# A change to a kernel

A Trainium2 kernel in Tile. Each change is traced through the code before it is run; then its result is given, and at the end why.

## The inputs

From the reference program:

~~~python
D_MODEL = 1024
BATCH = 1
SEQ = 256
DEPTH = 1
CHUNK = 64
N_MEM = 256
SB_HEADS = 8
SB_HEAD_DIM = 64
SB_WIDTH = SB_HEADS * SB_HEAD_DIM
SB_BLOCK = 128
CONV_CH = 256
CONV_WIDTH = 31
SSM_CH = 256
SSM_GROUP = 16
SSM_GROUPS = SSM_CH // SSM_GROUP
SSM_STATE = 64
MIX_WIDTH = SB_WIDTH + CONV_CH + SSM_CH
IN_PROJ = 3 * SB_WIDTH + 2 * CONV_CH + SSM_CH
XA_HEADS = 4
XA_HEAD_DIM = D_MODEL // XA_HEADS
XA_WIDTH = XA_HEADS * XA_HEAD_DIM
FFN_HIDDEN = ((int(math.ceil(8 * D_MODEL / 3)) + 255) // 256) * 256
EPS = 1e-6
DEPTH_2 = 2
GRID_W = 64
QBLOCK = 128
NORM_EPS = 1e-6
ROPE_THETA = 10000.0
NEG_INF = -1e30
MLA_HEADS = 8
MLA_Q_RANK = 384
MLA_KV_RANK = 256
MLA_NOPE = 64
MLA_ROPE = 32
MLA_V = 64
DIL_PAIRS = ((128, 1), (512, 4), (2048, 16))
DIL_HALF = 64
DIL_SLOTS = 4
DIL_GROUPS = len(DIL_PAIRS)
DIL_HEADS = DIL_SLOTS * DIL_GROUPS
DIL_HEAD_DIM = 64
GQA_HEADS = 16
GQA_KV_HEADS = 4
GQA_HEAD_DIM = 64
FFN_HIDDEN_2 = -(-8 * D_MODEL // (3 * 256)) * 256
def setup_inputs(seed=0):
    out = dict(first_inputs(seed))
    for name, value in second_inputs(seed + 1).items():
        if name != "x":
            out[name + "_2"] = value
    return out
def setup_inputs(seed=0):
    import zlib
    import numpy as np
    out = dict(_drawn_inputs(seed))
    spreads = {}
    factors = {'norm_mix_g': 2.799,
     'sb_q_norm_g': 8.0,
     'sb_k_norm_g': 8.0,
     'conv_ln_g': 5.487,
     'conv_ln_b': 5.408,
     'ssm_lam_re': 8.0,
     'branch_norm_g': 3.388,
     'norm_xa_g': 8.0,
     'norm_mem_g': 8.0,
     'xa_q_norm_g': 8.0,
     'xa_k_norm_g': 8.0,
     'norm_ffn_g': 4.391,
     'mix_norm_ab_2': 8.0,
     'mla_q_norm_2': 8.0,
     'mla_kv_norm_2': 8.0,
     'mix_norm_c_2': 8.0,
     'gqa_q_norm_2': 8.0,
     'gqa_k_norm_2': 8.0,
     'ffn_norm_2': 3.854,
     'final_norm_2': 2.837}
    for name, (base, spread) in spreads.items():
        noise = np.random.default_rng([zlib.crc32(name.encode()), seed]).standard_normal(out[name].shape)
        drawn = base * np.exp(spread * noise) if base else spread * noise
        out[name] = __import__('jax').numpy.asarray(drawn.astype(out[name].dtype))
    for name, factor in factors.items():
        out[name] = (out[name] * factor).astype(out[name].dtype)
    return out
~~~

## The kernel

This version passes the check below. Parts that the changes do not touch are left out, as marked.

~~~python
import math
from contextlib import ExitStack
import numpy as np
import concourse.bass as bass
import concourse.tile as tile
from concourse import mybir
from concourse._compat import with_exitstack
F32 = mybir.dt.float32
F32R = mybir.dt.float32r
I32 = mybir.dt.int32
AF = mybir.ActivationFunctionType
OP = mybir.AluOpType
# ... lines 13 to 16 left out
S = 256
# ... lines 18 to 129 left out
def block_kernel(ctx, tc, a, out, plan=None, made=None):
    nc = tc.nc
    V, A, G, T = nc.vector, nc.scalar, nc.gpsimd, nc.tensor
# ... lines 133 to 135 left out
    class PS:
# ... lines 137 to 139 left out
        wide, turn_t = False, 0
    def banks(c, mm=2, tr=2):
        PS.pool, PS.mm, PS.tr = pool("ps", c, bufs=1, space=PSUM), mm, tr
# ... lines 143 to 149 left out
    def C(n):
        o, w = CK[n]
        return ck[:, o:o + w]
    def P(n):
        o, w = PK[n]
        if PK_A <= o < PK_B:
            return PB.tile[:, o - PK_A:o - PK_A + w]
        o -= PK_B - PK_A if o >= PK_B else 0
        return pk[:, o:o + w]
    ident = C("ident")
# ... lines 160 to 166 left out
    class W:
        emitted, taken, gone = [], 0, 0
        step, last, freed = 0, -9, {}
    wp = pool("wp", bufs=1)
    def psum(tag, shape=(128, 512), bufs=2):
        return PS.pool.tile(list(shape), F32, name=tag, tag=tag, bufs=bufs)
    def acc():
        return psum("mm", bufs=PS.mm)
# ... lines 175 to 178 left out
        G.tensor_tensor(y, v, mhalf.to_broadcast([128, n]), op=OP.pow)
# ... lines 180 to 192 left out
    def emit(spec):
        key, r0, nk, cols, n, gain, eng = spec
# ... lines 195 to 199 left out
        for c0, cn, src in cols:
            nc.sync.dma_start(s3[:, :, c0:c0 + cn],
                              w[r0 * 128:(r0 + nk) * 128, src:src + cn].rearrange("(k p) n -> p k n", p=128))
        if gain is None:
            f = nk * n
            A.copy(hi[:, :f], st[:, :f])
            e.tensor_tensor(lo[:, :f], st[:, :f], hi[:, :f], op=OP.subtract)
        else:
            for k in range(nk):
                g = P(gain)[:, r0 + k:r0 + k + 1]
                A.activation(h3[:, k, :], s3[:, k, :], AF.Copy, scale=g)
                V.scalar_tensor_tensor(l3[:, k, :], s3[:, k, :], g, h3[:, k, :], op0=OP.mult, op1=OP.subtract)
        W.emitted.append((len(W.emitted), h3, l3))
    def wfree(piece):
        W.freed[piece[0]] = W.step
        while W.gone in W.freed:
            W.gone += 1
    def wahead(wait=4):
        n = len(W.emitted)
        if plan is not None and n < len(plan) and n - W.gone < RING and (n < RING or W.step - W.freed[n - RING] >= wait):
            emit(plan[n])
            W.last = W.step
    class BG:
        run, busy = [], False
    def beside(gen, rate):
        b = [gen, rate, 0.0]
        BG.run.append(b)
        return b
    def advance(b):
        if next(b[0], BG) is BG:
            BG.run.remove(b)
    def join(*bs):
        while any(b in BG.run for b in bs):
            for b in bs:
                if b in BG.run:
                    advance(b)
    def wtick():
        W.step += 1
        if W.step - W.last >= 3:
# ... lines 239 to 248 left out
    def wpiece(key, r0, nk, cols, n, gain=None, eng="V"):
        spec = (key, r0, nk, tuple(cols), n, gain, eng)
        if made is not None:
            made.append(spec)
        if W.taken == len(W.emitted):
            assert W.taken - W.gone < RING
            assert plan is None or plan[W.taken] == spec
            emit(spec)
            W.last = W.step
        assert plan is None or plan[W.taken] == spec
        W.taken += 1
        return W.emitted[W.taken - 1]
    def wpieces(key, k0, nk, c0, n, gain=None, engs="V"):
        per = max(1, PIECE // n)
        for i, k in enumerate(range(0, nk, per)):
            m = min(per, nk - k)
            yield k, m, wpiece(key, k0 + k, m, [(0, n, c0)], n, gain, engs[i % len(engs)])
# ... lines 266 to 271 left out
    def mm3(dst, xh, xl, wh, wl, first, last):
        T.matmul(dst, xh, wh, start=first, stop=False)
        T.matmul(dst, xh, wl, start=False, stop=False)
        T.matmul(dst, xl, wh, start=False, stop=last)
# ... lines 276 to 280 left out
    def tcols(t):
        return slice(t * 128, (t + 1) * 128)
    def acc2(n):
        PS.turn += 1
        if PS.spare and PS.turn % 2:
            return [scores(), scores()]
        return [acc(), acc()]
    def both(pieces, late):
        held = []
        for x in pieces:
            yield 0, x, False
            if late:
                held.append(x)
            else:
                yield 1, x, True
        for x in held:
            yield 1, x, True
    def proj_steps(xt, key, nk, chunks, evac, gain=None, engs="V", late=False):
        for ci, (c0, n) in enumerate(chunks):
            d = acc2(n)
            for t, (k, m, pc), last in both(wpieces(key, 0, nk, c0, n, gain, engs), late and ci == 0):
                for i in range(m):
                    mm3(d[t][:, :n], xt[0][:, k + i, tcols(t)], xt[1][:, k + i, tcols(t)],
                        pc[1][:, i, :], pc[2][:, i, :], k + i == 0, k + i == nk - 1)
                    yield
                if k + m == nk:
                    evac(t, ci, d[t][:, :n])
                if last:
                    wfree(pc)
# ... lines 310 to 321 left out
    def xt_tiles():
        NX.place ^= 1
        h = xtp.tile([128, 8, S], F32R, name="xh", tag=f"xh{NX.place}")
        l = xtp.tile([128, 8, S], F32R, name="xl", tag=f"xl{NX.place}")
        return h, l
    def put_T(xt, t, src, nk, dst_view=None, k0=0, gain=None):
        for k in range(0, nk, 4):
            m = min(4, nk - k)
            PS.turn_t += 1
            p = psum("z") if PS.wide and PS.turn_t % 3 else psum("tr", bufs=PS.tr)
            p3 = p.rearrange("p (k c) -> p k c", c=128)[:, :m, :]
            for i in range(m):
                T.transpose(p3[:, i, :], src[:, (k + i) * 128:(k + i + 1) * 128], ident)
            if gain is not None:
                for i in range(m):
                    h, l = (x[:, k0 + k + i, tcols(t)] for x in xt)
                    g = gain[:, k + i:k + i + 1]
                    A.activation(h, p3[:, i, :], AF.Copy, scale=g)
                    V.scalar_tensor_tensor(l, p3[:, i, :], g, h, op0=OP.mult, op1=OP.subtract)
            elif dst_view is None:
                h, l = (x[:, k0 + k:k0 + k + m, tcols(t)] for x in xt)
                A.copy(h, p3)
                V.tensor_tensor(l, p3, h, op=OP.subtract)
            else:
                h, l = (dst_view(x[:, k0 + k:k0 + k + m, :], t) for x in xt)
                pv = p3.rearrange("p k (l r) -> p k l r", r=4)
                A.copy(h, pv)
                V.tensor_tensor(l, pv, h, op=OP.subtract)
    def perm_view(x, t):
        return x.rearrange("p k (r l) -> p k l r", l=64)[:, :, 32 * t:32 * t + 32, :]
    class NX:
        xt, r, place = None, None, 1
    def row_done(t):
        if t == 0:
            NX.xt, NX.r = xt_tiles(), []
        xt = NX.xt
        defer(2 if t == 0 else 3, lambda: put_T(xt, t, xres[:, t, :], 8))
        NX.r.append(row_rstd(xres[:, t, :], D))
    def out_steps(xt, key, k0, nk, gain=None, done=None, engs="V"):
        def part(d, t, n, k, m, pc):
            for i in range(m):
                x = [y[:, k0 + k + i, tcols(t)] for y in xt]
                mm3(d, *x, pc[1][:, i, :], pc[2][:, i, :], k + i == 0, k + i == nk - 1)
                yield
# ... lines 366 to 371 stand in the diff
                for n in range(2):
                    d = acc()
                    if t == 0:
                        held[n] = []
                    for j, pcs in enumerate(held[n] if t else wpieces(key, k0, nk, n * 512, 512, gain, engs)):
                        if t == 0:
                            held[n].append(pcs)
                        yield from part(d, t, n, *pcs)
                        if t:
                            wfree(pcs[2])
                    add(d, t, n)
                done(t)
            return
        for n in range(2):
            d = [acc(), acc()]
            for k, m, pc in wpieces(key, k0, nk, n * 512, 512, gain, engs):
                for t in range(2):
                    yield from part(d[t], t, n, k, m, pc)
                    if k + m == nk:
                        add(d[t], t, n)
                wfree(pc)
    def add_out(*args, **kw):
        for _ in out_steps(*args, **kw):
            pass
    def head256(d, r, out3, t, ci):
        ss = sm.tile([128, 2], F32, name="ss2")
        for h in range(2):
            A.activation(junk[:, :256], d[:, h * 256:h * 256 + 256], AF.Square, scale=r, accum_out=ss[:, h:h + 1])
        rh = rstd_of(ss, 2, 256)
        V.tensor_scalar(rh, rh, r, None, op0=OP.mult)
        for h in range(2):
            A.activation(out3[:, h * 256:h * 256 + 256], d[:, h * 256:h * 256 + 256], AF.Copy, scale=rh[:, h:h + 1])
    def ffn(w_in, w_out, gain, done=None, half_done=None, midway=None):
        with ExitStack() as ctx_:
            fp = pool("ffn", ctx_, bufs=1)
            xt, r = NX.xt, NX.r
            od = [[psum("at", bufs=4) for _ in range(2)] for _ in range(2)]
            NJ = HID // 256
            hT = {}
            def first(j):
                hh = fp.tile([128, 2, S], F32R, name="hh", bufs=4)
                hl = fp.tile([128, 2, S], F32R, name="hl", bufs=4)
                ds = [acc(), acc()]
                pieces = ((k, wpiece(w_in, k, 2, [(0, 256, j * 256), (256, 256, HID + j * 256)], 512, gain))
                          for k in (0, 2, 4, 6))
                for t, (k, pc), last in both(pieces, j == 0):
                    d = ds[t]
                    for i in range(2):
                        mm3(d, xt[0][:, k + i, tcols(t)], xt[1][:, k + i, tcols(t)], pc[1][:, i, :], pc[2][:, i, :],
                            k + i == 0, k + i == 7)
                    if k == 6:
                        sg = fp.tile([128, 256], F32, name="sg", bufs=3)
                        A.activation(sg, d[:, :256], AF.Silu, scale=r[t])
# ... lines 425 to 427 left out
                    if last:
                        wfree(pc)
                hT[j] = (hh, hl)
            def turn(t, hu, hh, hl):
                p = psum("tr", bufs=PS.tr)
                p3 = p.rearrange("p (k c) -> p k c", c=128)[:, :2, :]
                for i in range(2):
                    T.transpose(p3[:, i, :], hu[:, i * 128:(i + 1) * 128], ident)
                A.copy(hh[:, :, tcols(t)], p3)
                V.tensor_tensor(hl[:, :, tcols(t)], p3, hh[:, :, tcols(t)], op=OP.subtract)
            def second(j, i, pc, t, cs=(0, 1)):
                hh, hl = hT[j]
                for n in cs:
                    ns = slice(n * 512, n * 512 + 512)
                    mm3(od[t][n], hh[:, i, tcols(t)], hl[:, i, tcols(t)], pc[1][:, 0, ns], pc[2][:, 0, ns],
                        j == 0 and i == 0, j == NJ - 1 and i == 1)
            def out_piece(j, i):
                return wpiece(w_out, 2 * j + i, 1, [(0, 1024, 0)], 1024)
            TAIL = 2
            for j in range(NJ):
# ... lines 448 to 450 left out
                if 1 <= j <= NJ - TAIL:
                    for i in range(2):
                        pc = out_piece(j - 1, i)
                        for t in range(2):
                            second(j - 1, i, pc, t)
                        wfree(pc)
            ws = {}
            for t in range(2):
                halves = ((0,), (1,)) if half_done and t else ((0, 1),)
                for cs in halves:
                    for j in range(NJ - TAIL, NJ):
                        if j == NJ - 1:
                            settle()
                        for i in range(2):
# ... lines 465 to 467 left out
                            if t and cs is halves[-1]:
                                wfree(ws[j, i])
                    for n in cs:
                        c = slice(n * 512, n * 512 + 512)
                        V.tensor_tensor(xres[:, t, c], xres[:, t, c], od[t][n], op=OP.add)
                        if half_done:
                            half_done(t, n)
                if done:
                    done(t)
# ... lines 477 to 483 left out
    kx = kvp.tile([128, 8, S], F32, name="kx")
    vx = kvp.tile([128, 2, D], F32, name="vx")
    with ExitStack() as c1:
# ... lines 487 to 489 left out
        p1 = pool("p1", c1, bufs=1)
        ce = ExitStack()
        pe = pool("pe", ce, bufs=1)
        xin = p1.tile([128, 2, D], F32, name="xin", tag="g8")
# ... lines 494 to 498 left out
        PB.tile = p1.tile([128, PK_B - PK_A], F32, name="pb")
# ... lines 500 to 503 left out
        def t8(n, w=8, dt=F32):
            return p1.tile([128, w], dt, name=n)
        def chan_major(c0, n, evac):
            ds = [acc() for _ in range(n // 256)]
            for k, m, pc in wpieces("w_in", 0, 8, c0, n, "norm_mix_g"):
                for i in range(n // 128):
                    d = ds[i // 2][:, i % 2 * S:i % 2 * S + S]
                    cs = slice(i * 128, (i + 1) * 128)
                    for q in range(m):
                        kk = k + q
                        h, l = (x[:, q, cs] for x in pc[1:])
                        T.matmul(d, h, xt[0][:, kk, :], start=kk == 0 and i % 2 == 0, stop=False, skip_group_check=True)
                        T.matmul(d, h, xt[1][:, kk, :], start=False, stop=False, skip_group_check=True)
                        T.matmul(d, l, xt[0][:, kk, :], start=False, stop=kk == 7, skip_group_check=True)
                        if q % 2:
                            wtick()
                    if k + m == 8:
                        evac(i, d)
                wfree(pc)
        uT = p1.tile([128, 2, S], F32, name="uT")
        ud = {}
        chan_major(2048, 256, ud.__setitem__)
        nc.sync.dma_start(ck[:, 128:], a["ck"][:, 128:])
        nc.sync.dma_start(PB.tile, a["pk"][:, PK_A:PK_B])
        nc.sync.dma_start(pk[:, PK_A:], a["pk"][:, PK_B:])
# ... lines 529 to 535 stand in the diff
        for i in range(2):
            V.tensor_tensor(uT[:, i, :], ud[i], rb, op=OP.mult)
        def exp8(x, n):
            big = 12582912.0
            x1, kf, r, p = (t8(n + s) for s in "xkrp")
            V.tensor_scalar(x1, x, -87.0, 88.0, op0=OP.max, op1=OP.min)
            V.tensor_scalar(kf, x1, 1.4426950408889634, big + 127.0, op0=OP.mult, op1=OP.add)
            V.tensor_scalar(p, kf, big + 127.0, None, op0=OP.subtract)
            yield
            V.scalar_tensor_tensor(r, p, -0.693359375, x1, op0=OP.mult, op1=OP.add)
            V.scalar_tensor_tensor(r, p, 2.12194440e-4, r, op0=OP.mult, op1=OP.add)
            V.tensor_scalar(kf.bitcast(I32), kf.bitcast(I32), 23, None, op0=OP.logical_shift_left)
            yield
            cs = [1.0 / 5040, 1.0 / 720, 1.0 / 120, 1.0 / 24, 1.0 / 6, 0.5, 1.0]
            V.tensor_scalar(p, r, cs[0], None, op0=OP.mult)
            for n_, cf in enumerate(cs[1:]):
                if n_ == 3:
                    yield
                V.scalar_tensor_tensor(p, p, cf, r, op0=OP.add, op1=OP.mult)
            V.scalar_tensor_tensor(p, p, 1.0, kf, op0=OP.add, op1=OP.mult)
# ... lines 556 to 558 left out
        def parameters():
            lr, li = P("lam_re"), P("lam_im")
            dt = yield from exp8(P("log_dt"), "ed")
            lrd = t8("lrd")
            V.tensor_tensor(lrd, lr, dt, op=OP.mult)
            mag = yield from exp8(lrd, "em")
# ... lines 565 to 569 left out
            V.tensor_scalar(nr[:, 0:8], th[:, 0:8], 1.0 / math.pi, big, op0=OP.mult, op1=OP.add)
            V.tensor_scalar(nr[:, 0:8], nr[:, 0:8], big, None, op0=OP.subtract)
            V.tensor_scalar(nr[:, 8:16], th[:, 0:8], 1.0 / math.pi, 0.5, op0=OP.mult, op1=OP.add)
            V.tensor_scalar(nr[:, 8:16], nr[:, 8:16], big, big, op0=OP.add, op1=OP.subtract)
# ... lines 574 to 576 left out
            for cc in (c1_, c2_, math.pi - c1_ - c2_):
                V.scalar_tensor_tensor(th, nr, -cc, th, op0=OP.mult, op1=OP.add)
            V.tensor_scalar(th[:, 8:16], th[:, 8:16], math.pi / 2, None, op0=OP.add)
            yield
            V.tensor_scalar(sg, nr, 0.5, big, op0=OP.mult, op1=OP.add)
# ... lines 582 to 584 left out
            V.tensor_scalar(sg, sg, -8.0, 1.0, op0=OP.mult, op1=OP.add)
# ... lines 586 to 589 left out
            for f_ in cf[1:]:
                V.scalar_tensor_tensor(sc, sc, f_, r2, op0=OP.add, op1=OP.mult)
            V.scalar_tensor_tensor(sc, sc, 1.0, th, op0=OP.add, op1=OP.mult)
# ... lines 593 to 597 left out
            V.tensor_scalar(ar, ar, -1.0, None, op0=OP.add)
# ... lines 599 to 602 left out
            V.tensor_tensor(den, den, t0, op=OP.add)
# ... lines 604 to 607 left out
            V.tensor_tensor(fr, fr, t0, op=OP.add)
# ... lines 609 to 614 left out
            b3 = [P(n).rearrange("p (i c) -> p i c", c=16) for n in ("b_re", "b_im")]
            frb, fib = (x[:, :, None].to_broadcast([128, 8, 16]) for x in (fr, fi))
            for im in range(2):
# ... lines 618 to 622 left out
                bd = pe.tile([128, 8, 32], F32, name=f"bd{im}")
                V.memset(bd, 0.0)
                for h in range(2):
                    pp = slice(64 * h, 64 * h + 64)
                    V.tensor_tensor(bd[pp, :, 16 * h:16 * h + 16], m1[pp], m2[pp], op=OP.add if im else OP.subtract)
                yield
                p = psum("tr", bufs=PS.tr)
                for hf in range(2):
                    T.transpose(p[:, hf * 128:hf * 128 + 128], bd[:, 4 * hf:4 * hf + 4, :].rearrange("p i c -> p (i c)"), ident)
                bt = p1.tile([128, 2, 128], F32, name=f"bT{im}")
                A.copy(bt, p[:, :256].rearrange("p (h c) -> p h c", c=128))
                SS.bT.append(bt)
            SS.mag = mag
            ph = SS.ph = p1.tile([128, 2, 8, 129], F32, name="ph")
# ... lines 637 to 641 left out
            for lv in range(7):
                n = 1 << lv
                for o in range(0, n, 32):
                    w = min(n, 32)
                    src, dst = ph[:, :, :, 1 + o:1 + o + w], ph[:, :, :, 1 + n + o:1 + n + o + w]
                    q = [pe.tile([128, 2, 8, w], F32, name=f"cq{w}", tag=f"cq{w}_{x}", bufs=1) for x in range(2)]
                    for x in range(2):
                        V.tensor_tensor(q[x], src, ph[:, x, :, n:n + 1][:, None].to_broadcast([128, 2, 8, w]), op=OP.mult)
# ... lines 650 to 652 left out
                    V.tensor_tensor(dst[:, 1], q[0][:, 1], q[1][:, 0], op=OP.add)
# ... lines 654 to 656 left out
        ab = p1.tile([128, 2, S], F32, name="ab", tag="ab")
        hc = p1.tile([128, 2, S + 30], F32, name="hc")
        V.memset(hc[:, :, 0:30], 0.0)
        gate = []
        def evac_ab(i, d):
            if i < 2:
                V.tensor_tensor(ab[:, i, :], d, rb, op=OP.mult)
            else:
                s = p1.tile([128, S], F32, name="cg", tag="t1k", bufs=3)
# ... lines 666 to 668 left out
                V.tensor_tensor(hc[:, i - 2, 30:], s, ab[:, i - 2, :], op=OP.mult)
# ... lines 670 to 678 left out
        vs = p1.tile([128, 2, 512], F32, name="vs")
        qkT = p1.tile([128, 2, 4, S], F32, name="qkT")
        gqk = t8("gqk", 1)
        V.scalar_tensor_tensor(gqk, P("sb_q"), 0.125, P("sb_k"), op0=OP.mult, op1=OP.mult)
        def evac_qkv(t, ci, d):
            if ci == 2:
                A.activation(vs[:, t, :], d, AF.Copy, scale=rx[t])
                return
            qk = p1.tile([128, 512], F32, name="qk", tag="t2k", bufs=3)
            sq = p1.tile([128, 512], F32, name="sq", tag="t2k", bufs=3)
            A.activation(sq, d, AF.Square, scale=rx[t])
            ss = sm.tile([128, 8], F32, name="ss8")
            V.tensor_reduce(ss, sq.rearrange("p (h d) -> p h d", d=64), axis=AX.X, op=OP.add)
# ... lines 692 to 696 left out
        def turn_qk(t, ci, qk):
            p = psum("tr", bufs=PS.tr)
            p3 = p.rearrange("p (k c) -> p k c", c=128)
            for i in range(4):
                T.transpose(p3[:, i, :], qk[:, i * 128:(i + 1) * 128], ident)
            if ci == 0:
                A.activation(qkT[:, 0, :, tcols(t)], p3, AF.Copy, scale=gqk)
            else:
                A.copy(qkT[:, 1, :, tcols(t)], p3)
        def qkv_chunk(c):
            proj(xt, "w_in", 8, [(c * 512, 512)], lambda t, ci, d: evac_qkv(t, c, d), "norm_mix_g")
        mk_r = p1.tile([128, 128], F32R, name="mk_r")
        V.tensor_copy(mk_r, C("maskneg"))
        id_r = p1.tile([128, 128], F32R, name="id_r")
        V.tensor_copy(id_r, ident)
        mix = p1.tile([128, 2, D], F32, name="mix", tag="g8")
        ob = mix[:, :, 0:512]
        def branch(t, d, c0, n):
            r = row_rstd(d, n)
            A.activation(mix[:, t, c0:c0 + n], d, AF.Copy, scale=r)
# ... lines 717 to 719 left out
        def heads():
            zs, es, ws = {}, {}, {}
            def front(h):
                pr = slice(64 * (h % 2), 64 * (h % 2) + 64)
                qT, kT = qkT[pr, 0, h // 2, :], qkT[pr, 1, h // 2, :]
                z = zs[h] = psum("z")
                T.matmul(z[:, 0:256], kT[:, 0:128], qT, start=True, stop=False, skip_group_check=True)
                T.matmul(z[:, 256:384], kT[:, 128:256], qT[:, 128:256], start=False, stop=False, skip_group_check=True)
                T.matmul(z[:, 0:128], id_r, mk_r, start=False, stop=True, skip_group_check=True)
                T.matmul(z[:, 256:384], id_r, mk_r, start=False, stop=True, skip_group_check=True)
                e1 = es[h] = LP.pool.tile([128, 384], F32, name="e1", bufs=2)
                A.activation(e1, z[:, :384], AF.Abs)
                A.activation(e1, e1, AF.Exp, scale=-1.0)
                A.activation(e1, e1, AF.Ln, bias=1.0)
                V.scalar_tensor_tensor(e1, z[:, :384], 0.0, e1, op0=OP.max, op1=OP.add)
            def middle(h):
                z, e1 = zs[h], es[h]
                T.matmul(z[:, 0:384], C("negU"), e1, start=False, stop=False, skip_group_check=True)
                T.matmul(z[:, 128:256], C("neg1"), e1[:, 256:384], start=False, stop=True, skip_group_check=True)
                w = ws[h] = LP.pool.tile([128, 384], F32, name="w", bufs=2)
                A.activation(w, z[:, :384], AF.Exp)
            def back(h):
                w = ws[h]
                if h % 4 == 0:
                    hold["o"] = psum("o", bufs=1)
                o = hold["o"].rearrange("p (t h d) -> p t h d", t=2, d=64)
                hs = slice(h * 64, h * 64 + 64)
                T.matmul(o[:, 0, h % 4, :], w[:, 0:128], vs[:, 0, hs], start=True, stop=True, skip_group_check=True)
                T.matmul(o[:, 1, h % 4, :], w[:, 128:256], vs[:, 0, hs], start=True, stop=False, skip_group_check=True)
                T.matmul(o[:, 1, h % 4, :], w[:, 256:384], vs[:, 1, hs], start=False, stop=True, skip_group_check=True)
                if h % 4 == 3:
                    A.copy(ob[:, :, (h - 3) * 64:(h + 1) * 64], hold["o"].rearrange("p (t c) -> p t c", t=2))
            for h in range(9):
                if h < 8:
                    front(h)
                yield
                yield
                if h:
                    back(h - 1)
                yield
                yield
# ... lines 761 to 794 stand in the diff
            cT.extend(LP.pool.tile([128, 2, S], F32R, name="cT" + x, tag="sp" + x) for x in "hl")
            for t in range(2):
# ... lines 797 to 804 stand in the diff
                mv = sm.tile([128, 2], F32, name="mv")
                V.bn_aggr(mv, bs)
                va = sm.tile([128, 1], F32, name="va")
                V.tensor_scalar(va, mv[:, 1:2], 1.0, EPS, op0=OP.mult, op1=OP.add)
                r = rsqrt(va, 1)
                yield
                yield
                ln = p1.tile([128, 256], F32, name="ln", tag="t1k", bufs=3)
                V.tensor_scalar(ln, cvt[:, t, :], mv[:, 0:1], r, op0=OP.subtract, op1=OP.mult)
                yield
                yield
                yield
                p = psum("tr", bufs=PS.tr)
                for i in range(2):
                    T.transpose(p[:, i * 128:i * 128 + 128], ln[:, i * 128:i * 128 + 128], ident)
                yield
                sl = p1.tile([128, 2, 128], F32, name="sl", tag="t1k", bufs=3)
                e2 = p1.tile([128, 2, 128], F32, name="e2", tag="t1k", bufs=3)
                for i in range(2):
                    V.tensor_scalar(sl[:, i, :], p[:, i * 128:i * 128 + 128], P("ln_g")[:, i:i + 1],
                                    P("ln_b")[:, i:i + 1], op0=OP.mult, op1=OP.add)
# ... lines 826 to 829 left out
                A.copy(cT[0][:, :, tcols(t)], sl)
                V.tensor_tensor(cT[1][:, :, tcols(t)], sl, cT[0][:, :, tcols(t)], op=OP.subtract)
        def conv_end():
            proj(cT, "conv_pw2_w", 2, [(0, 256)], lambda t, ci, d: branch(t, d, 512, 256))
        def smooth_step(o, x):
            A.activation(o, x, AF.Abs)
            A.activation(o, o, AF.Exp, scale=-1.0)
# ... lines 837 to 839 left out
        yT = p1.tile([128, 2, S], F32, name="yT")
        c3 = [P(n).rearrange("p (i c) -> p i c", c=32) for n in ("c_re", "c_im")]
        def scan():
            def tmp(n):
                return LP.pool.tile([128, 2, 2, S], F32, name=n, bufs=1)
            tail = []
            for q in range(4):
# ... lines 847 to 849 left out
                for i in range(2):
                    j = (2 * q + i) % 4
                    bu = pss.tile([128, 512], F32, name="bu")
                    for im in range(2):
                        T.matmul(bu[:, im * S:im * S + S], SS.bT[im][32 * j:32 * j + 32, hf, :],
# ... lines 855 to 863 left out
                V.tensor_tensor(v[:, :, 0], m1[:, :, 0], m2[:, :, 1], op=OP.add)
# ... lines 865 to 868 left out
                for c in range(2):
                    for i in range(2):
                        m = SS.mag[:, 2 * q + i:2 * q + i + 1].to_broadcast([128, 128])
                        for x in range(2):
                            vv = v[:, i, x, c * 128:c * 128 + 128]
                            V.tensor_tensor_scan(vv, m, vv, ini[:, i, x:x + 1] if c else 0.0, op0=OP.mult, op1=OP.add)
                        yield
                    if c == 0:
# ... lines 877 to 881 left out
                        V.tensor_tensor(ini[:, :, 1], u1[:, 0, :, 1], u1[:, 1, :, 0], op=OP.add)
                        yield
                for i in range(2):
                    for eng, m, f in ((V, m1, f4[0]), (G, m2, f4[1])):
                        eng.tensor_tensor(m[:, i].rearrange("p x (c t) -> p (x c) t", c=2),
# ... lines 887 to 892 left out
                def outputs(q=q, hf=hf, v=v):
# ... lines 894 to 896 left out
                    for i in range(2):
                        j = (2 * q + i) % 4
                        for x in range(2):
                            T.matmul(yp[32 * j:32 * j + 32, :S], c3[x][:, 2 * q + i, :],
                                     v[:, i, x, :], start=x == 0, stop=x == 1,
                                     skip_group_check=True, tile_position=(0, 32 * j))
                    if q % 2:
                        V.scalar_tensor_tensor(yT[:, hf, :], uT[:, hf, :], P("ssm_d")[:, hf:hf + 1], yp[:, :S],
                                               op0=OP.mult, op1=OP.add)
# ... lines 906 to 909 left out
        def evac_glu(t, ci, d):
            s = p1.tile([128, 256], F32, name="gs", tag="t1k", bufs=3)
# ... lines 912 to 914 left out
        def ssm_end():
            yh, yl = (LP.pool.tile([128, 2, S], F32R, name="y" + x, tag="sp" + x) for x in "hl")
            A.copy(yh, yT)
# ... lines 918 to 920 left out
        V.scalar_tensor_tensor(gx, P("xa_q"), 0.0625, P("xa_k"), op0=OP.mult, op1=OP.mult)
        def evac_k(t, ci, d):
            kt = p1.tile([128, 512], F32, name="kt", tag="t2k", bufs=3)
            head256(d, rm[t], kt, t, ci)
            defer(6, lambda: turn_kt(t, ci, kt))
        def turn_kt(t, ci, kt):
            p = psum("tr", bufs=PS.tr)
            p3 = p.rearrange("p (k c) -> p k c", c=128)
            for i in range(4):
                T.transpose(p3[:, i, :], kt[:, i * 128:i * 128 + 128], ident)
            for i in range(4):
                A.activation(kx[:, ci * 4 + i, tcols(t)], p3[:, i, :], AF.Copy, scale=gx[:, i % 2:i % 2 + 1])
        def k_chunk(c, e):
            proj(mt, "xa_wk", 8, [(c * 512, 512)], lambda t, ci, d: evac_k(t, c, d), "norm_mem_g", e)
        def v_chunk(c, e):
            proj(mt, "xa_wv", 8, [(c * 512, 512)],
                 lambda t, ci, d: A.activation(vx[:, t, c * 512:c * 512 + 512], d, AF.Copy, scale=rm[t]), "norm_mem_g", e)
        def sb_end():
            for t in range(2):
                branch(t, ob[:, t, :], 0, 512)
        def mix_T():
            PS.wide = True
            xv = a["x"][0].rearrange("(l r) d -> r l d", r=4)
            for r in range(4):
                nc.sync.dma_start(xres[64 * (r % 2):64 * (r % 2) + 64, r // 2, :], xv[r])
            xt = xt_tiles()
            for t in range(2):
                put_T(xt, t, mix[:, t, :], 8, perm_view)
            return xt
        bp = beside(parameters(), 1.3)
        chan_major(1536, 512, evac_ab)
        pre = A.preload_act_table_set("natural_log_exp_and_others")
        follow(pre, gate[-1])
# ... lines 954 to 960 stand in the diff
        settle()
# ... lines 962 to 975 stand in the diff
        join(bh, bc)
        sb_end()
        conv_end()
        join(bs)
        ssm_end()
        g = proj_steps(mt, "xa_wv", 8, [(512, 512)],
                       lambda t, ci, d: A.activation(vx[:, t, 512:], d, AF.Copy, scale=rm[t]), "norm_mem_g")
        take(g, 10)
# ... lines 984 to 991 stand in the diff
        banks(ctx)
    def dump(tag):
        if False:
            settle()
            store(xres)
            return True
        return False
    def store(y):
        ov = out[0].rearrange("(l r) d -> r l d", r=4)
        for r in range(4):
            nc.sync.dma_start(ov[r], y[64 * (r % 2):64 * (r % 2) + 64, r // 2, :])
    if dump("mix"):
        ckvx.close()
        return
    def attend(pp, sc, n, heads, v, o_evac, d, nm=None, dv=64, qs=None, copy=V.tensor_copy):
        w = n // heads
        if nm is None:
            nm = sm.tile([128, heads], F32, name="nm", tag=f"nm{heads}")
            V.tensor_reduce(nm, sc.rearrange("p (h w) -> p h w", h=heads), axis=AX.X, op=OP.max, negate=True)
        if qs is not None:
            V.tensor_tensor(nm, nm, qs, op=OP.mult)
        pr = pp.tile([128, n], F32, name="pr", tag="pr", bufs=PS.nb)
        su = sm.tile([128, heads], F32, name="su", tag=f"su{heads}")
        for h in range(heads):
            A.activation(pr[:, h * w:h * w + w], sc[:, h * w:h * w + w], AF.Exp, bias=nm[:, h:h + 1],
                         scale=1.0 if qs is None else qs[:, h:h + 1], accum_out=su[:, h:h + 1])
        rc = sm.tile([128, heads], F32, name="rc", tag=f"rc{heads}")
        V.reciprocal(rc, su)
        def second():
            p = psum("tr", bufs=PS.tr)
            nb = n // 128
            p3 = p.rearrange("p (k c) -> p k c", c=128)
            for i in range(nb):
                T.transpose(p3[:, i, :], pr[:, i * 128:i * 128 + 128], ident)
            pT = pp.tile([128, 4, 128], F32, name="pT", tag="pTh", bufs=PS.nb - 1)
            copy(pT[:, :nb, :], p3[:, :nb, :])
            per = nb // heads
            for h in range(heads):
                for kt in range(per):
                    T.matmul(d[:, h * dv:h * dv + dv], pT[:, h * per + kt, :], v(h, kt), start=kt == 0, stop=kt == per - 1)
            o_evac(d, rc)
        return second
    def attend_T(pp, sc, pv, qs=None):
        nm = sm.tile([128, 2], F32, name="nm", tag="nm2")
        V.tensor_reduce(nm, sc.rearrange("p (h w) -> p h w", h=2), axis=AX.X, op=OP.max, negate=True)
        if qs is not None:
            V.tensor_tensor(nm, nm, qs, op=OP.mult)
        pr = pp.tile([128, 2, 256], F32, name="pr", tag="pr", bufs=PS.nb)
        su = sm.tile([128, 2], F32, name="su", tag="su2")
        for h in range(2):
            A.activation(pr[:, h], sc[:, h * 256:h * 256 + 256], AF.Exp, bias=nm[:, h:h + 1],
                         scale=1.0 if qs is None else qs[:, h:h + 1], accum_out=su[:, h:h + 1])
# ... lines 1044 to 1047 left out
        def second():
            p = psum("tr", bufs=PS.tr)
            for kt in range(2):
                for h in range(2):
                    T.transpose(p[:, kt * 256 + h * 128:kt * 256 + h * 128 + 128], pr[:, h, kt * 128:kt * 128 + 128], ident)
            ph = pp.tile([128, 2, 256], F32R, name="pTh", tag="pTh", bufs=PS.nb - 1)
            pl = pp.tile([128, 2, 256], F32R, name="pTl", tag="pTl", bufs=2)
            p3 = p.rearrange("p (k c) -> p k c", k=2)
            A.copy(ph, p3)
# ... lines 1057 to 1059 left out
    def pv_T(d, v, ph, pl, first=True, last=True):
        for kt in range(2):
            vh, vl = v(kt)
            for i, (x, y) in enumerate(((vh, ph), (vl, ph), (vh, pl))):
                T.matmul(d, x, y[:, kt, :], start=first and kt == 0 and i == 0, stop=last and kt == 1 and i == 2,
                         skip_group_check=True)
# ... lines 1066 to 1072 left out
    with ExitStack() as c2:
        p2 = pool("p2", c2, bufs=1)
        PS.nb = 3
        xt, r = NX.xt, NX.r
        qx, kh, vh = ([p2.tile([128, 2048], F32R, name=n + e) for e in "hl"] for n in ("qx", "kxs", "vxs"))
        for src, dst in ((kx, kh), (vx, vh)):
            for h in range(2):
                c = slice(h * 1024, h * 1024 + 1024)
                s = src.rearrange("p a b -> p (a b)")[:, c]
                A.copy(dst[0][:, c], s)
                G.tensor_tensor(dst[1][:, c], s, dst[0][:, c], op=OP.subtract)
        qx, kh = ([x.rearrange("p (k c) -> p k c", c=S) for x in y] for y in (qx, kh))
        vh = [x.rearrange("p (t c) -> p t c", t=2) for x in vh]
        qs = p2.tile([128, 4, 2], F32, name="qs")
        def evac_q(t, ci, d):
# ... lines 1088 to 1090 left out
            for h in range(2):
                A.activation(junk[:, :256], qt[:, h * 256:h * 256 + 256], AF.Square, scale=r[t], accum_out=ss[:, h:h + 1])
            V.tensor_scalar(qs[:, 2 * ci:2 * ci + 2, t], rstd_of(ss, 2, 256), r[t], None, op0=OP.mult)
            defer(2, lambda: turn_q(t, ci, qt))
        def turn_q(t, ci, qt):
            p = psum("tr", bufs=PS.tr)
            p3 = p.rearrange("p (k c) -> p k c", c=128)
            for i in range(4):
                T.transpose(p3[:, i, :], qt[:, i * 128:i * 128 + 128], ident)
            h, l = (x[:, 4 * ci:4 * ci + 4, tcols(t)] for x in qx)
            A.copy(h, p3)
# ... lines 1102 to 1105 left out
        def tile_x(h):
            sc_ = scores()
            for t in range(2):
                for dk in range(2):
                    mm3(sc_[:, t * 256:t * 256 + 256], *(x[:, 2 * h + dk, tcols(t)] for x in qx),
                        *(x[:, 2 * h + dk, :] for x in kh), dk == 0, dk == 1)
            def pv(ph, pl):
# ... lines 1113 to 1117 left out
                A.copy(o, d3)
# ... lines 1119 to 1130 left out
        add_out(oxt, "xa_wo", 4, 4, None, row_done)
# ... lines 1132 to 1135 left out
    ffn("ffn_w_in", "ffn_w_out", "norm_ffn_g", row_done)
    if dump("ffn"):
        return
    with ExitStack() as c3_:
        p3_ = pool("p3", c3_, bufs=1)
        c3e = ExitStack()
        PS.nb = 3
        PS.spare = True
# ... lines 1144 to 1153 left out
        cos = C("mla_cos").rearrange("p (t f) -> p t f", t=2)
# ... lines 1155 to 1248 left out
        PS.spare = False
# ... lines 1250 to 1302 left out
        PS.nb = 4
        PS.spare = True
# ... lines 1305 to 1364 left out
        PS.spare = False
# ... lines 1366 to 1429 left out
def stream_order(arrays):
    import concourse.bacc as _bacc
    nc = _bacc.Bacc("TRN2", target_bir_lowering=False, num_devices=1)
    args = {n[3:-5]: nc.dram_tensor(n, v.shape, mybir.dt.from_np(v.dtype), kind="ExternalInput").ap()
# ... lines 1434 to 1439 left out
def kernel(**inputs):
# ... lines 1441 to 1444 left out
    for name, v in host_arrays(inputs).items():
        arrays[f"in_{name}_dram"] = v
        args[name] = nc.dram_tensor(f"in_{name}_dram", v.shape, mybir.dt.from_np(v.dtype), kind="ExternalInput").ap()
# ... lines 1448 to 1452 left out
~~~

## The check

Each version is built for the chip and then run in the instruction-level simulator with its race detector on. The run must end, and the outputs must be finite and agree with the reference within bounds. A version can fail by a data race, a semaphore race, a deadlock, NaN or inf, wrong values, a read of memory that it has not written, or a refusal by the build. The simulator fills memory that was never written with NaN and refuses most reads of bytes that still belong to an earlier tile. Tile gives a tile its slot at its first write; tiles of one tag take their slots in the order in which the code first writes them, while other ready work may be reordered; a deadlock over slots is found when the kernel is built.

## Change 1, to the kernel above

~~~diff
--- before.py
+++ after.py
@@ -366,6 +366,18 @@
         def add(d, t, n):
             c = slice(n * 512, n * 512 + 512)
             V.tensor_tensor(xres[:, t, c], xres[:, t, c], d, op=OP.add)
+        if nk == 8:
+            for n in range(2):
+                d = [psum("z"), psum("z")] if PS.wide and n else [acc(), acc()]
+                for t, (k, m, pc), last in both(wpieces(key, k0, nk, n * 512, 512, gain, engs), done and n):
+                    yield from part(d[t], t, n, k, m, pc)
+                    if k + m == nk:
+                        add(d[t], t, n)
+                        if done and n:
+                            done(t)
+                    if last:
+                        wfree(pc)
+            return
         if done:
             held = {}
             for t in range(2):
@@ -529,7 +541,7 @@
         rb = p1.tile([128, S], F32, name="rb")
         pb = psum("tr", bufs=PS.tr)
         for t in range(2):
-            dg = p1.tile([128, 128], F32, name="dg", tag="dgw", bufs=2)
+            dg = p1.tile([128, 128], F32, name="dg", tag="dgw", bufs=1)
             V.tensor_scalar(dg, ident, rx[t], None, op0=OP.mult)
             T.matmul(pb[:, tcols(t)], C("neg1"), dg, start=True, stop=True)
         A.activation(rb, pb[:, :S], AF.Copy, scale=-1.0)
@@ -761,34 +773,20 @@
                 if h < 8:
                     middle(h)
                 yield
-        cv = p1.tile([128, S], F32, name="cv")
+        cv = p1.tile([128, 2, S], F32, name="cv")
         cvt = p1.tile([128, 2, S], F32, name="cvt", tag="ab")
         dww = P("dw_w").rearrange("p (i w) -> p i w", i=2)
-        def conv_diag(i):
-            d = psum("z")
-            def weights(w):
-                m = p1.tile([128, 128], F32, name="dgw", tag="dgw", bufs=2)
-                if w < 31:
-                    A.activation(m, ident, AF.Copy, scale=dww[:, i, w:w + 1])
+        def taps(eng, i):
+            for w in range(31):
+                src, c = hc[:, i, w:w + S], dww[:, i, w:w + 1]
+                if not w:
+                    V.tensor_scalar(cv[:, i, :], src, c, P("dw_b")[:, i:i + 1], op0=OP.mult, op1=OP.add)
+                elif eng is V:
+                    V.scalar_tensor_tensor(cv[:, i, :], src, c, cv[:, i, :], op0=OP.mult, op1=OP.add)
                 else:
-                    V.tensor_scalar(m, ident, P("dw_b")[:, i:i + 1], -1.0, op0=OP.mult, op1=OP.mult)
-                return m
-            m = weights(0)
-            for w in range(32):
-                yield
-                for t in range(2):
-                    T.matmul(d[:, tcols(t)], hc[:, i, w + t * 128:w + t * 128 + 128] if w < 31 else C("neg1"), m,
-                             start=w == 0 and t == 0, stop=w == 31, skip_group_check=True)
-                if w < 31:
-                    m = weights(w + 1)
-            A.copy(cvt[:, :, i * 128:i * 128 + 128], d[:, :S].rearrange("p (t c) -> p t c", t=2))
-        def taps():
-            for w in range(31):
-                src, c = hc[:, 0, w:w + S], dww[:, 0, w:w + 1]
-                if w:
-                    V.scalar_tensor_tensor(cv, src, c, cv, op0=OP.mult, op1=OP.add)
-                else:
-                    V.tensor_scalar(cv, src, c, P("dw_b")[:, 0:1], op0=OP.mult, op1=OP.add)
+                    m = p1.tile([128, S], F32, name="tap", tag="t1k", bufs=3)
+                    A.activation(m, src, AF.Copy, scale=c)
+                    G.tensor_tensor(cv[:, i, :], cv[:, i, :], m, op=OP.add)
                 yield
         cT = []
         def conv_norm():
@@ -797,8 +795,9 @@
                 yield
                 yield
                 p = psum("tr", bufs=PS.tr)
-                T.transpose(p[:, :128], cv[:, tcols(t)], ident)
-                A.copy(cvt[:, t, 0:128], p[:, :128])
+                for i in range(2):
+                    T.transpose(p[:, i * 128:i * 128 + 128], cv[:, i, tcols(t)], ident)
+                A.copy(cvt[:, t, :], p[:, :256])
                 yield
                 bs = sm.tile([128, 6], F32, name="bs")
                 V.bn_stats(bs, cvt[:, t, :])
@@ -954,7 +953,7 @@
         cps.close()
         cps = ExitStack()
         banks(cps, 2, 1)
-        bd = beside(conv_diag(1), 0.6)
+        bd = beside(taps(G, 1), 0.6)
         qkv_chunk(0)
         bm = beside(mem_T(), 0.3)
         qkv_chunk(1)
@@ -962,14 +961,13 @@
         join(bp, bm)
         ce.close()
         LP.pool = pool("pl", c1, bufs=1)
-        bs, bt = beside(scan(), 1.0), beside(taps(), 0.6)
+        bs, bt = beside(scan(), 1.0), beside(taps(V, 0), 0.6)
         qkv_chunk(2)
         settle()
-        join(bd)
         bh = beside(heads(), 0.8)
         k_chunk(0, "V")
         k_chunk(1, "V")
-        join(bt)
+        join(bd, bt)
         bc = beside(conv_norm(), 1.0)
         v_chunk(0, "V")
         settle()
@@ -984,8 +982,7 @@
         mxt = mix_T()
         for _ in g:
             pass
-        for k in (0, 4):
-            add_out(mxt, "w_out", k, 4, "branch_norm_g", row_done if k else None)
+        add_out(mxt, "w_out", 0, 8, "branch_norm_g", row_done)
         PS.wide = False
         cps.close()
         css.close()
~~~

### Trace

Step 1. Hunks in order.
- `out_steps` gains an `nk == 8` branch: per n, two PSUM banks (`mm`, or `z` when `PS.wide and n`), with pieces ordered by `both`.
- `dg` (tag `dgw`) goes from 2 slots to 1.
- `cv` grows to [128, 2, 256]; `conv_diag` goes, and with it a `z` bank and the `dgw` weights; `taps(eng, i)` replaces it, with tile `tap` in tag `t1k`.
- `conv_norm` transposes two blocks and copies 256 columns.
- `bd` becomes `taps(G, 1)` and `bt` becomes `taps(V, 0)`; `join(bd)` moves to `join(bd, bt)`.
- Two `add_out` calls with nk 4 become one with nk 8.

Step 2. The `nk == 8` loop. With n = 0, `done and n` is 0, so `both` yields (0, x, False), (1, x, True) per piece, and each piece is freed after t = 1. `part` reads `y[:, k0 + k + i, tcols(t)]` with k0 = 0, covering indices 0..7 of an [128, 8, S] tile. The start flag is set only at k+i == 0 and the stop at 7. At the last piece `add` runs for each t. With n = 1 and `done` given, all pieces run for t = 0 with last False, then `add(d[0], 0, 1)` and `done(0)`; the held pieces then run for t = 1, each freed after its part, with `add(d[1], 1, 1)` and `done(1)` at the last one before its `wfree`. `row_done(0)` thus comes after both halves of row 0 are added, and `row_done(1)` after both halves of row 1. Sums match the old two-pass add.

Step 3. Could holding pieces break `assert W.taken - W.gone < RING`? PIECE and RING are left out. At n = 1 the branch holds the pieces of 8 k-blocks at width 512. The passing `ffn` holds four pieces `wpiece(w_in, k, 2, ...)` for k = 0, 2, 4, 6 when j == 0: these are 8 k-blocks at width 512 in pieces of 1024 columns, so PIECE is at least plausibly 1024, giving four here too. The old `done` branch held two n of 4 blocks, the same 8 block-columns and the same piece count whenever `per` divides 4. No larger hold than the removed call's arises in that case. The plan is recorded by the same code through `made`, so the spec assertion follows the new order.

Step 4. Can the `z` banks lock? `z` has 2 slots. mix_T's `put_T` tiles in `z` are released by their A copy and V subtract. d[0] then takes one slot and is released by `add(d[0], 0, 1)`. After `done(0)` the deferred `put_T` of row 0 may ask for `z` while d[1] accumulates in the other. It gets d[0]'s slot, whose release depends only on matmuls and an add already ahead of it in code order. A second `put_T` tile waits for readers of the first, which do not need d[1]. If instead the `put_T` writes precede d[1]'s first write, the same argument holds. Each tile is one bank of [128, 512] F32, so no `start` clears the bits of a group in another live tile.

Step 5. What does row_done(0) overwrite? `xt_tiles` flips `NX.place`; the first x takes one place, `mt` presumably the next (its creation is left out), `mxt` the first again, and row_done the `mt` place. The last reader of `mt`, generator `g`, is drained by `for _ in g: pass` before `add_out`. The deferred row-1 `put_T` asks for its bank when it runs, from whichever `PS.pool` is then open, as it also did for the old call.

Step 6. `dg` with one slot. t = 0: V writes, PE reads; t = 1: V waits for that matmul, then writes. The matmul needs nothing from t = 1, so the single slot only serialises. No other printed `dgw` user remains.

Step 7. `taps(G, 1)` by hand. w = 0: `V.tensor_scalar(cv[:, 1, :], hc[:, 1, 0:256], c, P("dw_b")[:, 1:2], mult, add)` writes all 256 columns before any read. w = 1: A writes `tap` = hc[:, 1, 1:257]·c, G adds it into cv. w = 30: src is 30:286, exactly the end of S + 30. `hc` columns 0:30 come from the memset and 30: from `evac_ab`, in `chan_major(1536, ...)` before `bd` starts. G operands are all SBUF F32, and Copy with a [128,1] scale is the form the removed `weights` used. The Trainium skill says GpSimd handles elementwise work but has no PSUM port; none is touched here.

Step 8. Does tag `t1k` with 3 slots lock? A `tap` is written and read within one trip with no yield between. Trip w waits for G's add three taps back, which needs only earlier A and G work. Other printed holders: `cg` finishes inside `chan_major`; `ln`, `sl`, `e2` start after `join(bd, bt)`; `gs` is in `evac_glu`, whose call is left out but is named for `ssm_end`. Tile [128, 256] F32 is 1 KiB, the tag's size.

Step 9. Are G on cv[:, 1] and V on cv[:, 0] a race? They share a tile but occupy bytes 1024..2047 and 0..1023 of each partition. Reads and writes of one half are a chain that Tile orders by access history; the GpSimd adds are lane-local, so the skill's caution about Pool instructions reading another core's partitions does not bite: each core rereads its own 16.

Step 10. `conv_norm`. For t, i: cv[:, i, tcols(t)] is 128 × 128, put in p columns i·128; `A.copy(cvt[:, t, :], p[:, :256])` fills every column bn_stats reads. Channel block i lands at columns i·128, matching the removed writes to `cvt[:, :, 128:256]` and `cvt[:, t, 0:128]`. `cvt` shares tag `ab`; its first write now comes later, after `ab`'s last read in `evac_ab`. Both generators are exhausted before `bc` starts.

Step 11. Moving `join(bd)`: it drained the `z` holder before `heads`. With no `z` in taps, heads has both slots.

Step 12. Space: `cv` adds 1024 B, `dgw` drops 512 B, net +512 B per partition while p1 is open. The total cannot be formed.

Step 13. Any other caller with nk == 8 and `done` in left-out lines would now read both row tiles in n = 0 instead of all of t = 0 first; whether there is such a caller, and whether it steps the generator before row 1 exists, is not printed.

Step 14. No printed line yields a fault. The riskiest new access is the `z` bank pair around `row_done(0)`, closed by `add(d[t], t, n)` standing before `done(t)`. What remains is the 512 B and unseen callers. The forecast is a pass.

Verdict before the run: it passes the check (chance of passing: 83 in 100).

### Result

The version passed the check. It also gave the right result on a Trainium2 chip.

## Why change 1 passed

A near version was refused by the build:

~~~text
ValueError: I-565: Engine Pool is invalid for TensorScalarPtr instruction. Must be DVE. A scalar_tensor_tensor runs only on the Vector engine (DVE), and the compiler refuses the program. Use nc.vector.scalar_tensor_tensor
  line 276, in mm3: wtick()
  line 247, in wtick: advance(b)
  line 229, in advance: if next(b[0], BG) is BG:
  line 783, in taps: eng.scalar_tensor_tensor(cv[:, i, :], src, c, cv[:, i, :], op0=OP.mult, op1=OP.add)
~~~

From that version to this one:

~~~diff
--- before.py
+++ after.py
@@ -542,5 +542,5 @@
         pb = psum("tr", bufs=PS.tr)
         for t in range(2):
-            dg = p1.tile([128, 128], F32, name="dg", tag="dgw", bufs=2)
+            dg = p1.tile([128, 128], F32, name="dg", tag="dgw", bufs=1)
             V.tensor_scalar(dg, ident, rx[t], None, op0=OP.mult)
             T.matmul(pb[:, tcols(t)], C("neg1"), dg, start=True, stop=True)
@@ -780,8 +780,12 @@
             for w in range(31):
                 src, c = hc[:, i, w:w + S], dww[:, i, w:w + 1]
-                if w:
-                    eng.scalar_tensor_tensor(cv[:, i, :], src, c, cv[:, i, :], op0=OP.mult, op1=OP.add)
+                if not w:
+                    V.tensor_scalar(cv[:, i, :], src, c, P("dw_b")[:, i:i + 1], op0=OP.mult, op1=OP.add)
+                elif eng is V:
+                    V.scalar_tensor_tensor(cv[:, i, :], src, c, cv[:, i, :], op0=OP.mult, op1=OP.add)
                 else:
-                    eng.tensor_scalar(cv[:, i, :], src, c, P("dw_b")[:, i:i + 1], op0=OP.mult, op1=OP.add)
+                    m = p1.tile([128, S], F32, name="tap", tag="t1k", bufs=3)
+                    A.activation(m, src, AF.Copy, scale=c)
+                    G.tensor_tensor(cv[:, i, :], cv[:, i, :], m, op=OP.add)
                 yield
         cT = []
~~~

The easiest place to break was the tap recurrence handed to the Pool engine by `taps(G, 1)`. A fused multiply-add there would be `scalar_tensor_tensor`, and the near version issued exactly that as `eng.scalar_tensor_tensor(...)` with `eng` bound to `G`. The build refused it with "Engine Pool is invalid for TensorScalarPtr instruction. Must be DVE". The rule comes from that message.

In this version the fused form is reached only under `elif eng is V:`. Trip 0 is `V.tensor_scalar` for both channel halves. For `G`, trips 1 to 30 split the work: `A.activation(m, src, AF.Copy, scale=c)` makes the product and `G.tensor_tensor(cv[:, i, :], cv[:, i, :], m, op=OP.add)` adds it.

The split needs a product buffer. The tile `tap` in tag `t1k` with `bufs=3` holds it, written and read within one trip with no `yield` between, so its slot waits only on work that stands earlier in the code: from trip 4 on the add three taps back, before that the readers of tiles such as `cg` that held the slots of `t1k`. All operands of the add are SBUF tiles from `p1`, which fits the Trainium skill's GPSIMD page: that engine has no PSUM access.

The trace in hindsight. The forecast was right. Step 7 decided it: it ran the `G` path for w = 0, 1 and 30 and found a plain `tensor_tensor` add over SBUF operands. It did not quote `elif eng is V:`, nor ask whether `scalar_tensor_tensor` may run on `G`, so the near version's fault went unnamed, and the last step ranked another place as riskiest.

Recounted, step 8 is false in a detail: it says that the add a slot waits for needs only earlier `A` and `G` work, but the adds start from `cv[:, 1, :]`, which `V.tensor_scalar` writes in trip 0. That write stands earlier in the code, so the conclusion of no lock holds. Step 7's last window 30:286 ends at S + 30 = 286, and step 8's wait of three taps follows from `bufs=3` from trip 4 on.

Step 3 guessed PIECE and could not see RING, step 5 guessed where `mt` sits, and steps 8 and 13 left unseen callers open. The result settles those doubts only for this program and these inputs, on both the simulator and the chip.

To carry over. When a loop body is moved from the Vector engine to GpSimd, check every instruction it issues for that engine: `scalar_tensor_tensor` runs only on the Vector engine, so look for the branch that keeps it there and for the slots of the temporary that replaces it.
